# A change to a kernel

A Trainium2 kernel in raw Bass for eight cores. Each change is traced through the code before it is run; then its result is given, and at the end why.

## The inputs

From the reference program:

~~~python
D_MODEL = 1024
BATCH = 8
SEQ = 2048
DEPTH = 1
DEC_BATCH = 128
DEC_SEQ = 1
PAST_LEN = 16384
PAGE_SIZE = 128
D_CONV = D_MODEL
CONV_WIDTH = 31
D_POOL = D_MODEL
POOL_WINDOWS = (2, 4, 8, 16)
POOL_GROUPS = len(POOL_WINDOWS)
POOL_GW = D_POOL // POOL_GROUPS
POOL_MAX = 16
D_FF = ((8 * D_MODEL // 3 + 127) // 128) * 128
N_MOD = 9
D_IN = 2 * D_CONV + D_POOL + 2 * D_MODEL
DN_ALPHA = (2.0 * DEPTH) ** 0.25
DN_BETA = (8.0 * DEPTH) ** -0.25
FFN_RES = 0.5
LN_EPS = 1e-5
kernel_name = "gated_conv_pool_macaron_decoder_step"
def setup_inputs(seed: int = 0) -> dict:
    key = jax.random.key(seed)
    ks = jax.random.split(key, 32)
    f32 = jnp.float32
    def nrm(k, shape, scale):
        return jax.random.normal(k, shape, f32) * scale
    def gain(k, shape):
        return 1.0 + 0.05 * jax.random.normal(k, shape, f32)
    L = DEPTH
    return {
        "x_prompt": nrm(ks[0], (BATCH, SEQ, D_MODEL), 1.0),
        "x_sample": nrm(ks[1], (DEC_BATCH, DEC_SEQ, D_MODEL), 1.0),
        "state_conv": nrm(ks[2], (L, DEC_BATCH, CONV_WIDTH - 1, D_CONV), 0.5),
        "state_pool": nrm(ks[3], (L, DEC_BATCH, POOL_MAX - 1, D_POOL), 1.0),
        "c_prompt": nrm(ks[4], (BATCH, D_MODEL), 1.0),
        "c_sample": nrm(ks[5], (DEC_BATCH, D_MODEL), 1.0),
        "w_ada": nrm(ks[6], (L, D_MODEL, N_MOD * D_MODEL), 0.5 * D_MODEL ** -0.5),
        "b_ada": nrm(ks[7], (L, N_MOD * D_MODEL), 0.01),
        "ffn1_w_in": nrm(ks[8], (L, D_MODEL, 2 * D_FF), D_MODEL ** -0.5),
        "ffn1_w_out": nrm(ks[9], (L, D_FF, D_MODEL), DN_BETA * D_FF ** -0.5),
        "ln1_g": gain(ks[10], (L, D_MODEL)),
        "ln1_b": nrm(ks[11], (L, D_MODEL), 0.02),
        "w_in": nrm(ks[12], (L, D_MODEL, D_IN), D_MODEL ** -0.5),
        "conv_w": nrm(ks[13], (L, CONV_WIDTH, D_CONV), CONV_WIDTH ** -0.5),
        "conv_b": nrm(ks[14], (L, D_CONV), 0.02),
        "conv_ln_g": gain(ks[15], (L, D_CONV)),
        "conv_ln_b": nrm(ks[16], (L, D_CONV), 0.02),
        "w_conv_out": nrm(ks[17], (L, D_CONV, D_MODEL), D_CONV ** -0.5),
        "pool_w": nrm(ks[18], (L, POOL_GROUPS, POOL_GW, POOL_GW), POOL_GW ** -0.5),
        "pool_scale": 1.0 + 0.1 * jax.random.normal(ks[19], (L, D_POOL), f32),
        "w_pool_out": nrm(ks[20], (L, D_POOL, D_MODEL), D_POOL ** -0.5),
        "w_out": nrm(ks[21], (L, D_MODEL, D_MODEL), DN_BETA * D_MODEL ** -0.5),
        "ln2_g": gain(ks[22], (L, D_MODEL)),
        "ln2_b": nrm(ks[23], (L, D_MODEL), 0.02),
        "ffn2_w_in": nrm(ks[24], (L, D_MODEL, 2 * D_FF), D_MODEL ** -0.5),
        "ffn2_w_out": nrm(ks[25], (L, D_FF, D_MODEL), DN_BETA * D_FF ** -0.5),
        "ln3_g": gain(ks[26], (L, D_MODEL)),
        "ln3_b": nrm(ks[27], (L, D_MODEL), 0.02),
    }
~~~

## The kernel

This version passes the check below. Parts that the changes do not touch are left out, as marked.

~~~python
import numpy as np
from contextlib import ExitStack
import concourse.bass as bass
import concourse.mybir as mybir
from concourse.bass_utils import run_bass_kernel_spmd
F32 = mybir.dt.float32
BF16 = mybir.dt.bfloat16
AF = mybir.ActivationFunctionType
ALU = mybir.AluOpType
AX = mybir.AxisListType
D = 1024
KC = 8
DFF = 2816
FC = 22
NP = 1024
SW = 16
EPS = 1e-5
ALPHA = 2.0 ** 0.25
EPS_DN = EPS / (ALPHA * ALPHA)
# ... lines 20 to 33 stand in the diff
class Grp:
    def __init__(self, name, w, nb):
        self.name = name
        self.W = w
        self.NB = nb
        self.tiles = [(c, nb) for c in range(0, w, nb)]
        self.nt = len(self.tiles)
        self.s = w > NP
# ... lines 42 to 53 left out
def rect(x):
# ... lines 55 to 59 left out
    p0, f0 = divmod(x.offset, row)
    hi = f0 + 1
    for st, n in dims[1:]:
        hi += st * (n - 1)
    return (x.tensor.name, p0, p0 + dims[0][1], f0 * es, hi * es)
class Sched:
    ENGS = ("pe", "act", "dve", "pool", "sp")
# ... lines 67 to 71 left out
    def add(self, eng, fn, reads=(), writes=(), dma_sem=None, n_dma=0):
        deps = []
        seen = set()
        op = Op(eng, fn, deps)
        def push(o):
            if id(o) not in seen:
                seen.add(id(o))
                deps.append(o)
        rr = [rect(x) for x in reads]
        ww = [rect(x) for x in writes]
        for n, p0, p1, b0, b1 in rr:
            for r in self.rec.get(n, ()):
                if r[5] and r[0] < p1 and p0 < r[1] and r[2] < b1 and b0 < r[3]:
                    push(r[4])
        for n, p0, p1, b0, b1 in ww:
            keep = []
            for r in self.rec.get(n, ()):
                if r[0] < p1 and p0 < r[1] and r[2] < b1 and b0 < r[3]:
                    push(r[4])
                    if p0 <= r[0] and r[1] <= p1 and b0 <= r[2] and r[3] <= b1:
                        continue
                keep.append(r)
            self.rec[n] = keep
        if dma_sem is not None:
            c = self.dma_counts.get(dma_sem, 0) + 16 * n_dma
            self.dma_counts[dma_sem] = c
            op.dma_sem = dma_sem
            op.dma_val = c
        for n, p0, p1, b0, b1 in rr:
            lst = self.rec.setdefault(n, [])
            if dma_sem is None:
                lst[:] = [r for r in lst if r[5] or r[4].eng != eng or r[4].dma_sem is not None
                          or (r[0], r[1], r[2], r[3]) != (p0, p1, b0, b1)]
            lst.append((p0, p1, b0, b1, op, False))
        for n, p0, p1, b0, b1 in ww:
            self.rec.setdefault(n, []).append((p0, p1, b0, b1, op, True))
        self.ops[eng].append(op)
        self.all_ops.append(op)
        return op
# ... lines 111 to 123 left out
    def emit(self, eng, handle, prog_sems, dma_sems):
        waited = {}
        for op in self.ops[eng]:
            need = {}
            for d in op.deps:
                if d.dma_sem is not None:
                    key, val, sem = ("dma", d.dma_sem), d.dma_val, dma_sems[d.dma_sem]
# ... lines 131 to 139 left out
            ins = op.fn(handle)
            if op.marked:
                ins.then_inc(prog_sems[eng], 1)
class Background:
    def __init__(self):
        self.gens = []
    def add(self, g):
        self.gens.append(g)
    def step(self, n=1):
        for _ in range(n):
            while self.gens:
# ... lines 151 to 155 left out
    def drain(self):
        while self.gens:
            self.step()
def build_program():
    nc = bass.Bass("TRN2", target_bir_lowering=False)
    S = Sched()
    bg = Background()
    def din(name, shape):
        return nc.dram_tensor(name, list(shape), F32, kind="ExternalInput").ap()
    def dout(name, shape):
        return nc.dram_tensor(name, list(shape), F32, kind="ExternalOutput").ap()
    def dscr(name, shape, dt):
        return nc.dram_tensor(name, list(shape), dt, kind="Internal").ap()
    x_d = {"a": din("x_a", [KC, 128, GA.W]), "b": din("x_b", [KC, 128, GB.W])}
    sconv = din("sconv", [SW, 30, D])
    spool = din("spool", [SW, 15, D])
    sconvT = din("sconvT", [KC, 128, SW * 30])
    spoolT = din("spoolT", [KC, 128, SW * 15])
    c_all = din("c_all", [128, KC * 17])
    w_ada = din("w_ada", [18, 128, SLOT])
    ba_d = din("b_ada", [128, 72])
    pv_d = din("pvec", [128, 80])
    ffn_in_w = [din("ffn1_w_in", [11, 128, SLOT]), din("ffn2_w_in", [11, 128, SLOT])]
    ffn_out_w = [din("ffn1_w_out", [KC, 128, FC * 128]), din("ffn2_w_out", [KC, 128, FC * 128])]
    w_in = din("w_in", [10, 128, SLOT])
    w_co = din("w_conv_out", [2, 128, SLOT])
    w_po = din("w_pool_out", [2, 128, SLOT])
# ... lines 183 to 189 stand in the diff
    invc_d = din("invc", [128, 64])
    y_d = {"a": dout("y_a", [KC, 128, NP + SW]), "b": dout("y_b", [KC, 128, NP])}
    ncp_d = dout("ncp", [128, KC * 32])
    npp_d = dout("npp", [128, KC * NQ * UH])
    gls_d = dout("gls_o", [128, KC * SW])
    ups_d = dout("ups_o", [128, KC * SW])
    ncs_d = dout("ncs", [SW, 29, D])
    nps_d = dout("nps", [SW, 14, D])
# ... lines 198 to 212 stand in the diff
        cws = sb("cws", [128, KC, 31])
# ... lines 214 to 220 stand in the diff
        VS = sb("VS", [128, NG * (GHAL + NM)], BF16)
        ring = sb("ring", [128, NSLOT, SLOT], BF16)
        scr = [sb("scr0", [128, GA.W]), sb("scr1", [128, GA.W])]
# ... lines 224 to 230 stand in the diff
        gls = sb("gls", [128, KC, SW])
        ups = sb("ups", [128, KC, SW])
        ctx = sb("ctx", [128, KC, SW])
# ... lines 234 to 256 stand in the diff
        def dma(eng, sem, pairs, reads, writes, **kw):
            SEMS.setdefault(sem, None)
            def fn(e):
                ins = None
                for (dst, src) in pairs:
                    ins = e.dma_start(out=dst, in_=src, **kw)
                    ins.then_inc(SEMS[sem], 16)
                return ins
            return S.add(eng, fn, reads=reads, writes=writes, dma_sem=sem, n_dma=len(pairs))
        def dk(name, i):
            return (name, 0, 1, i, i + 1)
        def aps(*xs):
            return [x for x in xs if not isinstance(x, (int, float))]
        def act(out, in_, func, bias=0.0, scale=1.0):
            S.add("act", lambda e: e.activation(out=out, in_=in_, func=func, bias=bias, scale=scale),
                  reads=[in_] + aps(bias, scale), writes=[out])
        def tt(out, in0, in1, op, eng="dve"):
            S.add(eng, lambda e: e.tensor_tensor(out=out, in0=in0, in1=in1, op=op), reads=[in0, in1], writes=[out])
        def stt(out, in0, scalar, in1, op0, op1):
            S.add("dve", lambda e: e.scalar_tensor_tensor(out=out, in0=in0, scalar=scalar, in1=in1, op0=op0, op1=op1),
                  reads=[in0, in1] + aps(scalar), writes=[out])
        def tsc(out, in0, s1, s2, op0, op1):
            S.add("dve", lambda e: e.tensor_scalar(out=out, in0=in0, scalar1=s1, scalar2=s2, op0=op0, op1=op1),
                  reads=[in0] + aps(s1, s2), writes=[out])
        def cpy(out, in_, eng="dve"):
            S.add(eng, lambda e: e.tensor_copy(out=out, in_=in_), reads=[in_], writes=[out])
        def mset(out, v, eng="dve"):
            S.add(eng, lambda e: e.memset(out, v), writes=[out])
        def pb(b, g):
            return ps[:, 3 * b:3 * b + g.nt, 0:g.NB]
        def pbs(b):
            return ps[:, 3 * b + 2, 328:344]
        def P3(ap, g):
            return ap.rearrange("p (t n) -> p t n", n=g.NB)
        def mm(outs, lhs, rhs, nk, order=None, mid=None):
            order = list(range(nk)) if order is None else list(order)
            for i, k in enumerate(order):
                lt, rt = lhs(k), rhs(k)
                if mid is not None and i == nk // 2:
                    mid()
                def fn(e, i=i, lt=lt, rt=rt):
                    ins = None
                    for o, c0, n in outs:
                        ins = e.matmul(o, lt, rt[:, c0:c0 + n], start=(i == 0), stop=(i == nk - 1))
                    return ins
                S.add("pe", fn, reads=[lt] + [rt[:, c0:c0 + n] for _, c0, n in outs], writes=[o for o, _, _ in outs])
# ... lines 303 to 305 left out
        def wblock(src, n=SLOT, key=()):
# ... lines 307 to 322 left out
        class Feed:
            def __init__(self, g, src, name, order, c0=0, n=None, slots=None, sem="xi"):
                n = g.W if n is None else n
                self.args = (g, src, name, order, c0, n, sem)
# ... lines 327 to 329 left out
            def load(self):
                g, src, name, order, c0, n, sem = self.args
                if self.at < len(order):
# ... lines 333 to 335 left out
                    dma("sp", sem + str(i), [(ap, src[oc][:, c0:c0 + n])], [dk(name, oc)], [ap])
# ... lines 337 to 342 left out
        def ada_block(i):
# ... lines 344 to 346 left out
            def fn(e):
                ins = None
                for m in range(4):
                    for k in range(KC):
                        ins = e.matmul(ps[:, bank, m * 17:(m + 1) * 17], v[:, k, m * 128:(m + 1) * 128], cT[:, k, :],
# ... lines 352 to 354 left out
            pieces = [(2 * i, 2, 0), (8 + 2 * i, 2, 34)] if i < 4 else [(4 * i, 4, 0)]
            for idx, n, o in pieces:
                src = ps[:, bank, o:o + n * 17].rearrange("p (m t) -> p m t", t=17)
# ... lines 358 to 360 left out
                if m in (1, 4, 7):
                    stt(dst, src, 1.0, bb, ALU.add, ALU.add)
                elif m in gate_f:
                    stt(dst, src, gate_f[m], bb, ALU.mult, ALU.add)
                else:
                    tt(dst, src, bb, ALU.add)
        def h_main(g, c, src, mb, eng):
            hh = h_t[g.name]
            if eng == "dve":
                tsc(hh[:, c, 0:NP], src[:, 0:NP], modp(mb + 1, c), modp(mb, c), ALU.mult, ALU.add)
            else:
                act(hh[:, c, 0:NP], src[:, 0:NP], AF.Identity, bias=modp(mb, c), scale=modp(mb + 1, c))
        def h_samp(g, c, src, mb):
            if g.s:
                hh = h_t[g.name]
                t = ts[:, 4 + c % 2, :]
                tt(t, src[:, NP:NP + SW], mods(mb + 1, c), ALU.mult)
                tt(hh[:, c, NP:NP + SW], t, mods(mb, c), ALU.add)
        def setup():
            dma("sp", "s_c", [(cin[:, :, :], c_all.rearrange("p (c t) -> p c t", t=17))], [], [cin[:, :, :]])
            dma("sp", "s_p", [(baT[:, :], ba_d[:, :]), (pT[:, :], pv_d[:, :])], [], [baT[:, :], pT[:, :]])
            for i in range(4):
                o = VB[:, 2 * i * GA.W:(2 * i + 2) * GA.W].rearrange("p (c n) -> p c n", c=2)
                dma("sp", "s_x%d" % i, [(o, x_d["a"][2 * i:2 * i + 2].rearrange("c p n -> p c n"))], [], [o])
            mset(ones_bf[:, :], 1.0 / D)
            mset(epsT[:, 0:1], EPS)
            mset(epsT[:, 1:2], EPS_DN)
            mset(h_t["a"][:, :, NP + SW:GA.W], 0.0)
            act(cT[:, :, :], cin[:, :, :], AF.Silu)
            for m, f in gate_f.items():
                b = baT[:, m * 8:(m + 1) * 8]
                S.add("dve", lambda e, b=b, f=f: e.tensor_scalar_mul(out=b, in0=b, scalar1=f), reads=[b], writes=[b])
            for i in range(4):
                ada_block(i)
                for c in (2 * i, 2 * i + 1):
# ... lines 396 to 415 stand in the diff
            for c in range(KC):
                h_main(GB, c, f.got[c], 0, "act")
                f.load()
                yield
        def sample_loads(src, n):
            o = VS[:, 0:2 * KC * n].bitcast(F32).rearrange("p (c n) -> p c n", n=n)
            dma("sp", "sx%d" % n, [(o, src.rearrange("c p n -> p c n"))], [], [o])
            return o
        def sample_conv_state(buf, c):
            a3 = buf[:, c, :].rearrange("p (s k) -> p s k", k=30)
            w = cws[:, c, 0:30].unsqueeze(1).to_broadcast([128, SW, 30])
            tt(a3, a3, w, ALU.mult)
            o = ctx[:, c, :]
            S.add("dve", lambda e: e.tensor_reduce(out=o, in_=a3, axis=AX.X, op=ALU.add), reads=[a3], writes=[o])
            b = pv("conv_b", c)
            S.add("dve", lambda e: e.tensor_scalar_add(out=o, in0=o, scalar1=b), reads=[o, b], writes=[o])
        def sample_pool_state(buf, c):
# ... lines 433 to 435 left out
            S.add("dve", lambda e: e.tensor_reduce(out=o, in_=a3, axis=AX.X, op=ALU.add), reads=[a3], writes=[o])
            if w > 2:
                S.add("dve", lambda e: e.tensor_scalar_mul(out=o, in0=o, scalar1=1.0 / w), reads=[o], writes=[o])
        def fold_loads():
            o = VS[:, FO:FO + SLOT].bitcast(F32)
            dma("sp", "s_pw", [(o, pool_w[:, :])], [], [o])
        def fold_scale():
            o = VS[:, FO:FO + SLOT].bitcast(F32)
            for i in range(8):
                f = 0.5 if i < 2 else 1.0
                tsc(poolw[:, i // 2, i % 2, :], o[:, i * 256:(i + 1) * 256], pv("pscale", i), f, ALU.mult, ALU.mult)
        def fold_src(half):
            o = 0 if half else FO
            return VS[:, o:o + SLOT]
        def fold_weight(half):
            dma("pool", "s_wp%d" % half, [(fold_src(half), w_po[half])], [], [fold_src(half)], max_dma_last_dim=8192)
        def fold_step(n):
# ... lines 453 to 455 left out
            gi, ic = divmod(c, 2)
            bk = ps[:, 6 + c % 2, :]
            def fn(e):
                ins = None
                for j in range(2):
                    ins = e.matmul(bk, poolw[:, gi, j, ic * 128:(ic + 1) * 128], wsrc[:, 2 * gi + j, :], start=(j == 0), stop=(j == 1))
# ... lines 462 to 484 left out
        def resid(g, pp, samp, oc, gm, x, r0=0, n=None, sums=True):
            n = g.W if n is None else n
            first, last = oc == 0, oc == KC - 1
            hh = h_t[g.name]
            v = chunk(VB, g, oc)[:, r0:r0 + n]
            nt, nb = pp.shape[1], pp.shape[2]
# ... lines 491 to 507 left out
            sq = scr[oc % 2][:, r0:r0 + n]
            act(sq, v, AF.Square)
            def later():
# ... lines 511 to 513 left out
                for i, a in ((0, v), (1, sq)):
                    acc = lnsum(g, i, r0, n)
                    src = held_first[0][i] if held_first[0] is not None else acc
# ... lines 517 to 542 left out
        def ln_stats(g, c0, n):
# ... lines 544 to 546 left out
            def st(e):
# ... lines 548 to 551 left out
        def finish_stats(p6, p7, ms, rs_):
            act(ms, p6, AF.Copy)
            act(rs_, p6, AF.Square)
            tt(rs_, p7, rs_, ALU.subtract)
# ... lines 556 to 558 left out
        def gen_ln(g, gname, bname, mod, dst, dname, tiles=None):
            tiles = g.tiles if tiles is None else tiles
# ... lines 561 to 565 left out
            ms, rs_ = mean_sb[:, r0:r0 + rn], rstd_sb[:, r0:r0 + rn]
# ... lines 567 to 571 left out
            for k in range(KC + 2):
                if mod is not None and k >= 2:
                    h_samp(g, k - 2, xs[k - 2], mod)
                if k < KC:
                    v = chunk(VB, g, k)[:, r0:r0 + rn]
                    tt(v, v, ms, ALU.subtract)
                    stt(v, v, pv(gname, k), rs_, ALU.mult, ALU.mult)
                c = k - 1
                if 0 <= c < KC:
                    v = chunk(VB, g, c)[:, r0:r0 + rn]
                    if mod is None:
                        act(v, v, AF.Identity, bias=pv(bname, c))
                        nn = min(rn, (NP + SW if g.s else NP) - r0)
                        dma("sp", "yo%d" % c, [(dst[c][:, r0:r0 + nn], v[:, 0:nn])], [v[:, 0:nn]], [dk(dname, c)])
                    else:
                        xs[c] = v
                        act(v, v, AF.Identity, bias=pv(bname, c))
                        dma("sp", "xo%d" % c, [(dst[c], v)], [v], [dk(dname, c)])
                        h_main(g, c, v, mod, "act")
                yield
        def pieces(b, g, c0, c1):
            out = []
            while c0 < c1:
                t, o = divmod(c0, g.NB)
                n = min(c1 - c0, g.NB - o)
                out.append((ps[:, 3 * b + t, o:o + n], c0, n))
                c0 += n
            return out
# ... lines 600 to 602 left out
        def mixer(g, x1name, x1src):
            first = g is GA
            hh = h_t[g.name]
            hrhs = lambda k: hh[:, k, :]
            def pooled(c):
                return pool3[:, c * g.W:(c + 1) * g.W]
            def siluln(c):
                return chunk(VS, g, c)
            def merged(c):
                return pool3[:, c * g.W:(c + 1) * g.W]
# ... lines 613 to 624 stand in the diff
                    ws[0] = wblock(w_in[2 + c // 4])
                    ws[1] = wblock(w_in[c // 4])
                o = (c % 4) * 128
                z = scr[c % 2][:, 0:g.W]
                for b in (0, 1):
                    v = sl(ws[b], KC, 512)
                    mm(bank(b, g), lambda k, v=v, o=o: v[:, k, o:o + 128], hrhs, KC)
                    if b == 0:
                        act(P3(z, g), pb(0, g), AF.Sigmoid)
                        if c > 0:
                            bg.step(1)
                st = glst[:, c % 2, :]
                if g.s:
                    n1 = 2 * g.NB
                    tt(st[:, 0:n1].rearrange("p (t n) -> p t n", n=g.NB), ps[:, 3:5, 0:g.NB], z[:, 0:n1].rearrange("p (t n) -> p t n", n=g.NB), ALU.mult)
                    tt(st[:, n1:NP], ps[:, 5, 0:NP - n1], z[:, n1:NP], ALU.mult)
# ... lines 641 to 678 stand in the diff
            gb_w = [wblock(w_in[8]), wblock(wp_dr[0], key=[wpk(0)])]
            if first:
                for b in range(2):
                    mset(UPQ[:, 3 * b, :, 0:UH], 0.0)
            for i, c in enumerate(UORD):
                gi = c // 2
                w = POOL_W[gi]
                us = ublk[c // 4]
                v = sl(us, KC, 512)
                o = (c % 4) * 128
                b = i % 2
                mm(bank(b, g), lambda k, v=v, o=o: v[:, k, o:o + 128], hrhs, KC)
                U, P, Q = UPQ[:, 3 * b], UPQ[:, 3 * b + 1], UPQ[:, 3 * b + 2]
# ... lines 692 to 700 stand in the diff
                act(uhalo[:, c, :, :], U[:, :, NM:UR], AF.Copy)
# ... lines 702 to 737 stand in the diff
                v = sl(s, KC, 512)
                cc = oc % 4
                mm(bank(0, g), lambda k: v[:, k, cc * 128:(cc + 1) * 128], hrhs, KC)
# ... lines 741 to 773 stand in the diff
                stt(csb[:, :, :], gls[:, :, :], 1.0, cws[:, :, 30:31].to_broadcast([128, KC, SW]), ALU.mult, ALU.mult)
                tt(csb[:, :, :], csb[:, :, :], ctx[:, :, :], ALU.add)
                cpy(sbf[:, :, 0, :], csb[:, :, :])
                tt(sbf[:, :, 1, :], csb[:, :, :], csb[:, :, :], ALU.mult)
                so = ps[:, 7, 0:32]
                def fn(e):
                    ins = None
                    for c in range(KC):
                        ins = e.matmul(so, ones_bf[:, :], sbf[:, c].rearrange("p a n -> p (a n)"), start=(c == 0), stop=(c == KC - 1))
                    return ins
                S.add("pe", fn, reads=[sbf[:, :, :, :], ones_bf[:, :]], writes=[so])
                t0, t1 = ts[:, 0, :], ts[:, 1, :]
                cpy(t0, so[:, 0:16])
                tt(t1, t0, t0, ALU.mult)
                tt(t1, so[:, 16:32], t1, ALU.subtract)
                rstd_of(t1, 0)
                yield
                b3 = lambda t: t.unsqueeze(1).to_broadcast([128, KC, SW])
                p3 = lambda nm: pT[:, PV[nm] * 8:PV[nm] * 8 + 8].unsqueeze(2).to_broadcast([128, KC, SW])
                cs = csb[:, :, :]
                tt(cs, cs, b3(t0), ALU.subtract)
                tt(cs, cs, b3(t1), ALU.mult)
                tt(cs, cs, p3("cln_g"), ALU.mult)
                tt(cs, cs, p3("cln_b"), ALU.add)
                so2 = VS[:, 0:KC * g.W].rearrange("p (c n) -> p c n", n=g.W)[:, :, NP:NP + SW]
                act(so2, cs, AF.Silu)
# ... lines 800 to 802 left out
            def gated(w_g0, wy, rhs_fn, order, gate_b, w0=None):
                for half in range(2):
                    s_g, s_y = w0 if w0 and half == 0 else (wblock(w_in[w_g0 + half]), wy(half))
                    vy = sl(s_y, KC, 512)
                    for cc in range(4):
                        oc = half * 4 + cc
# ... lines 809 to 834 left out
        def tail(g, f, gm, src, name):
# ... lines 836 to 854 left out
            for part, (r0, rn) in enumerate(parts):
                feed = feeds[part]
                for oc in range(KC):
                    v = wsl[oc].rearrange("p (k n) -> p k n", n=128)
                    bk = 3 * (oc % 2) + part if part < 2 else (2, 5, 0, 3, 1, 4)[oc % 6]
# ... lines 860 to 960 left out
        S.finalize()
        prog_sems = {k: es.enter_context(nc.semaphore("prog_" + k)) for k in Sched.ENGS}
        for n in list(SEMS):
            SEMS[n] = es.enter_context(nc.semaphore("d_" + n))
        with nc.Block() as block:
            @block.tensor
            def _(e):
                S.emit("pe", e, prog_sems, SEMS)
            @block.scalar
            def _(e):
                S.emit("act", e, prog_sems, SEMS)
            @block.vector
            def _(e):
                S.emit("dve", e, prog_sems, SEMS)
            @block.gpsimd
            def _(e):
                S.emit("pool", e, prog_sems, SEMS)
            @block.sync
            def _(e):
                S.emit("sp", e, prog_sems, SEMS)
                for n, total in S.dma_counts.items():
                    e.wait_ge(SEMS[n], total)
# ... lines 983 to 998 stand in the diff
    return np.ascontiguousarray(w.reshape(k // 128, 128, n // cw, cw).transpose(2, 1, 0, 3).reshape(n // cw, 128, (k // 128) * cw))
def _tile_ffn(w):
    a = w.reshape(KC, 128, 2, 11, 256).transpose(3, 1, 0, 2, 4)
    return np.ascontiguousarray(a.reshape(11, 128, SLOT))
def _fm(v):
    return np.ascontiguousarray(v.reshape(-1, 128).T)
def make_in_maps(x_prompt, x_sample, state_conv, state_pool, c_prompt, c_sample,
                 w_ada, b_ada, ffn1_w_in, ffn1_w_out, ln1_g, ln1_b,
                 w_in, conv_w, conv_b, conv_ln_g, conv_ln_b, w_conv_out,
                 pool_w, pool_scale, w_pool_out, w_out, ln2_g, ln2_b,
                 ffn2_w_in, ffn2_w_out, ln3_g, ln3_b):
    f = lambda a: np.ascontiguousarray(np.asarray(a, dtype=np.float32))
    mask, bones, invc = _consts()
# ... lines 1012 to 1025 stand in the diff
    order = []
    for i in range(4):
        order += [2 * i, 2 * i + 1, 8 + 2 * i, 8 + 2 * i + 1]
    order += list(range(16, 72))
    wa = wa[:, cols[order].reshape(-1)]
    pw = f(pool_w)[0].transpose(0, 2, 1).reshape(4, 2, 128, 256).transpose(2, 0, 1, 3).reshape(128, 2048)
    shared = {
        "w_ada": _tile_w(wa, 512), "b_ada": _fm(f(b_ada)[0]), "pvec": np.ascontiguousarray(pvec),
        "ffn1_w_in": _tile_ffn(f(ffn1_w_in)[0]), "ffn2_w_in": _tile_ffn(f(ffn2_w_in)[0]),
        "ffn1_w_out": _tile_w(f(ffn1_w_out)[0], 128), "ffn2_w_out": _tile_w(f(ffn2_w_out)[0], 128),
        "w_in": _tile_w(f(w_in)[0], 512), "w_conv_out": _tile_w(f(w_conv_out)[0], 512),
# ... lines 1037 to 1043 stand in the diff
    sc, sp = f(state_conv)[0], f(state_pool)[0]
    cp, cs = f(c_prompt), f(c_sample)
    in_maps = []
    for i in range(8):
        m = dict(shared)
        xg = xp[i].reshape(2, NM, NQ, KC, 128).transpose(0, 3, 4, 2, 1).reshape(2, KC, 128, NP)
        sl = slice(16 * i, 16 * i + 16)
        xa = np.zeros((KC, 128, GA.W), np.float32)
        xa[:, :, 0:NP] = xg[0]
        xa[:, :, NP:NP + SW] = xs[sl, 0, :].T.reshape(KC, 128, SW)
        m["x_a"] = xa
        m["x_b"] = np.ascontiguousarray(xg[1])
        m["sconv"] = np.ascontiguousarray(sc[sl])
        m["spool"] = np.ascontiguousarray(sp[sl])
        m["sconvT"] = np.ascontiguousarray(sc[sl].transpose(2, 0, 1).reshape(KC, 128, SW * 30))
        m["spoolT"] = np.ascontiguousarray(sp[sl].transpose(2, 0, 1).reshape(KC, 128, SW * 15))
        call = np.concatenate([cp[i:i + 1], cs[sl]], axis=0)
        m["c_all"] = np.ascontiguousarray(call.T.reshape(KC, 128, 17).transpose(1, 0, 2).reshape(128, KC * 17))
        in_maps.append(m)
    return in_maps
def kernel(**inputs):
# ... lines 1065 to 1068 left out
    res = run_bass_kernel_spmd(nc, in_maps, core_ids=list(range(8)))
    R = res.results
    yp, ys, ncp, npp, ncs, nps = [], [], [], [], [], []
    for i in range(8):
        r = R[i]
        ya, yb = r["y_a"], r["y_b"]
# ... lines 1075 to 1084 stand in the diff
        nps.append(np.concatenate([r["nps"], u1], axis=1))
    c = lambda a: np.ascontiguousarray(a).astype(np.float32)
    return (c(np.stack(yp, axis=0)), c(np.concatenate(ys, axis=0)), c(np.stack(ncp, axis=0)[None]),
            c(np.stack(npp, axis=0)[None]), c(np.concatenate(ncs, axis=0)[None]), c(np.concatenate(nps, axis=0)[None]))
~~~

## The check

Each version is built for the chip and then run in the instruction-level simulator with its race detector on. The run must end, and the outputs must be finite and agree with the reference within bounds. A version can fail by a data race, a semaphore race, a deadlock, NaN or inf, wrong values, a read of memory that it has not written, or a refusal by the build. The simulator fills memory that was never written with NaN and refuses most reads of bytes that still belong to an earlier tile. The race detector takes semaphore waits and drains, with what follows from them, as order. Queue order serves between TensorE's matmuls and transposes, except in the row-tile case below; on another engine it does not order a compute instruction's write after an earlier compute instruction's read, whatever the distance. It also counts as data races, when nothing orders them, two engines on one PSUM bank and 32-partition quadrant, reads included; two matmuls from different row tiles of one tiling mode into one bank and quadrant; and two Pool instructions in which different Q7 cores both read or both write the same 16 partitions, the cores being counted from each operand's start partition. A wait on an engine's compute instruction covers its earlier compute instructions. Most reads of SBUF or PSUM bytes last written under another tensor's name are refused, padding included.

## Change 1, to the kernel above

~~~diff
--- before.py
+++ after.py
@@ -20,14 +20,15 @@
 POOL_W = (2, 4, 8, 16)
 NSLOT = 4
 SLOT = 4096
-NQ = 4
-NM = 256
-NG = 32
-ND = 9
-GHAL = 8
-UH = 6
+NQ = 8
+NM = 128
+NG = 64
+ND = 5
+GHAL = 4
+UH = 4
 UR = UH + NM
-NTOEP = 7
+NTOEP = 12
+TW = ND * 128
 FO = 4352
 PV = {n: i for i, n in enumerate(
     ["ln1_g", "ln1_b", "ln2_g", "ln2_b", "ln3_g", "ln3_b", "conv_b", "cln_g", "cln_b", "pscale"])}
@@ -183,7 +184,7 @@
     w_o = din("w_out", [2, 128, SLOT])
     pool_w = din("pool_w", [128, 2048])
     cws_d = din("conv_ws", [128, KC * 31])
-    cwv_d = din("conv_wv", [128, NG * 36])
+    cwv_d = din("conv_wv", [128, NG * ND * NQ])
     cpv_d = din("conv_pv", [128, 3 * NG])
     mask_d = din("mask", [128, 128])
     bo_d = din("bones", [128, 128])
@@ -198,15 +199,14 @@
     xr_d = {(n, i): dscr("xr%d%s" % (i, n), [KC, 128, g.W], F32)
             for n, g in (("a", GA), ("b", GB)) for i in (1, 2)}
     wp_dr = dscr("wp_dr", [2, 128, SLOT], BF16)
-    tp_dr = dscr("tp_dr", [NG, 128, 36 * 32], BF16)
+    tp_dr = dscr("tp_dr", [NG // 2, 128, 2 * TW], BF16)
     es = ExitStack()
     with es:
         def sb(name, shape, dt=F32):
             return es.enter_context(nc.sbuf_tensor(name, list(shape), dt))
         ones_bf = sb("ones_bf", [128, 128], BF16)
         bones = sb("bones_sb", [128, 128], BF16)
-        mask = sb("mask_sb", [128, 32, 4], BF16)
-        cwv = sb("cwv", [128, NG, 36], BF16)
+        mask = sb("mask_sb", [128, 128 // NQ, NQ], BF16)
         cpv = sb("cpv", [128, 3, NG])
         pT = sb("pT", [128, 80])
         baT = sb("baT", [128, 72])
@@ -214,7 +214,7 @@
         modT = sb("modT", [128, 72, 17])
         cin = sb("cin", [128, KC, 17])
         cT = sb("cT", [128, KC, 17], BF16)
-        invc = sb("invc_sb", [128, 4, 4, 4])
+        invc = sb("invc_sb", [128, 4, NQ, 16 // NQ])
         epsT = sb("epsT", [128, 2])
         h_t = {"a": sb("hA", [128, KC, GA.W], BF16), "b": sb("hB", [128, KC, GB.W], BF16)}
         VB = sb("VB", [128, KC * GA.W])
@@ -224,7 +224,7 @@
         XS = sb("XS", [128, 3, GA.W])
         mean_sb = sb("mean_sb", [128, GA.W])
         rstd_sb = sb("rstd_sb", [128, GA.W])
-        R = sb("R", [128, 22976], BF16)
+        R = sb("R", [128, 23072], BF16)
         poolw = sb("poolw", [128, 4, 2, 256], BF16)
         ghalo = sb("ghalo", [128, NG, GHAL], BF16)
         uhalo = sb("uhalo", [128, KC, NQ, UH])
@@ -234,23 +234,24 @@
         mpv = sb("mpv", [128, KC, SW])
         csb = sb("csb", [128, KC, SW])
         sbf = sb("sbf", [128, KC, 2, SW], BF16)
-        ncp_sb = sb("ncp_sb", [128, KC, NQ, 8])
+        ncp_sb = sb("ncp_sb", [128, KC, NQ, 32 // NQ])
         ts = sb("ts", [128, 6, SW])
         ps = es.enter_context(nc.psum_tensor("ps", [128, 8, 512], F32))
         def hid(g, j):
             return R[:, j * g.W:(j + 1) * g.W]
         pool3 = R[:, 0:8352]
-        UPQ = R[:, 8352:8352 + 12576].bitcast(F32).rearrange("p (b q n) -> p b q n", b=6, q=NQ)
-        glst = R[:, 20928:22976].rearrange("p (s n) -> p s n", s=2)
-        scb = R[:, 20928:21952].rearrange("p (t a n) -> p t a n", t=2, a=2)
-        slst = R[:, 18848:22944].rearrange("p (s g n) -> p s g n", s=4, g=4)
+        UPQ = R[:, 8352:8352 + 12672].bitcast(F32).rearrange("p (b q n) -> p b q n", b=6, q=NQ)
+        glst = R[:, 21024:23072].rearrange("p (s n) -> p s n", s=2)
+        scb = R[:, 21024:22048].rearrange("p (t a n) -> p t a n", t=512 // NM, a=2)
+        slst = R[:, 18848:22944].rearrange("p (s g n) -> p s g n", s=4, g=NQ)
         GP = VS[:, :].rearrange("p (g n) -> p g n", n=GHAL + NM)
-        tst = VS[:, 0:7 * 1152].rearrange("p (s n) -> p s n", n=1152)
+        tst = VS[:, 0:6 * 2 * TW].rearrange("p (s n) -> p s n", n=2 * TW)
+        cwv = h_t["b"][:, :, :].rearrange("p c n -> p (c n)")[:, 0:NG * ND * NQ].rearrange("p (g n) -> p g n", g=NG)
         conv = VB[:, 0:8192].rearrange("p (g n) -> p g n", n=NM)
         sqc = [scr[i // 2][:, (i % 2) * 512:(i % 2) * 512 + 512] for i in range(4)]
         xs_bf = XS[:, :, :].rearrange("p s n -> p (s n)").bitcast(BF16)
-        toep = [xs_bf[:, i * 1152:(i + 1) * 1152] for i in range(5)] + [
-            poolw[:, :, :, :].rearrange("p a b n -> p (a b n)")[:, 0:1152], cwv[:, :, :].rearrange("p g n -> p (g n)")]
+        pw_bf = poolw[:, :, :, :].rearrange("p a b n -> p (a b n)")
+        toep = [xs_bf[:, i * TW:(i + 1) * TW] for i in range(9)] + [pw_bf[:, i * TW:(i + 1) * TW] for i in range(3)]
         def chunk(base, g, c):
             return base[:, c * g.W:(c + 1) * g.W]
         SEMS = {}
@@ -396,20 +397,21 @@
                     h_main(GA, c, chunk(VB, GA, c), 0, "dve")
                     h_samp(GA, c, chunk(VB, GA, c), 0)
         def consts_early():
-            dma("pool", "s_w", [(mask[:, :, :], mask_d.rearrange("p (c q) -> p c q", q=4)),
-                                (cwv[:, :, :], cwv_d.rearrange("p (g n) -> p g n", n=36))],
+            dma("pool", "s_w", [(mask[:, :, :], mask_d.rearrange("p (c q) -> p c q", q=NQ)),
+                                (cwv[:, :, :], cwv_d.rearrange("p (g n) -> p g n", g=NG))],
                 [], [mask[:, :, :], cwv[:, :, :]])
             dma("sp", "s_k", [(cws[:, :, :], cws_d.rearrange("p (c k) -> p c k", k=31)),
                               (cpv[:, :, :], cpv_d.rearrange("p (r g) -> p r g", g=NG)),
-                              (invc[:, :, :, :], invc_d.rearrange("p (g q m) -> p g q m", g=4, q=4))],
+                              (invc[:, :, :, :], invc_d.rearrange("p (g q m) -> p g q m", g=4, q=NQ))],
                 [], [cws[:, :, :], cpv[:, :, :], invc[:, :, :, :]])
         def consts_late():
             dma("pool", "s_v", [(bones[:, :], bo_d[:, :])], [], [bones[:, :]])
         def build_toep(gi):
-            o = tst[:, gi % 7, :]
-            tt(o.rearrange("p (d c q) -> p d c q", d=ND, q=4), mask[:, :, :].unsqueeze(1).to_broadcast([128, ND, 32, 4]),
-               cwv[:, gi, :].rearrange("p (d q) -> p d q", q=4).unsqueeze(2).to_broadcast([128, ND, 32, 4]), ALU.mult)
-            dma("sp", "tw%d" % (gi % 7), [(tp_dr[gi], o)], [o], [dk("tp_dr", gi)])
+            o = tst[:, gi % 6, :]
+            n = 128 // NQ
+            tt(o.rearrange("p (d c q) -> p d c q", c=n, q=NQ), mask[:, :, :].unsqueeze(1).to_broadcast([128, 2 * ND, n, NQ]),
+               cwv[:, 2 * gi:2 * gi + 2, :].rearrange("p g (d q) -> p (g d) q", q=NQ).unsqueeze(2).to_broadcast([128, 2 * ND, n, NQ]), ALU.mult)
+            dma("sp", "tw%d" % (gi % 6), [(tp_dr[gi], o)], [o], [dk("tp_dr", gi)])
         def gen_h0b():
             f = Feed(GB, x_d["b"], "x_b", list(range(KC)), slots=[XS[:, 0, 0:GB.W], XS[:, 1, 0:GB.W]])
             f.fill()
@@ -613,12 +615,13 @@
             mset(GP[:, :, 0:GHAL], 0.0) if first else cpy(GP[:, :, 0:GHAL], ghalo[:, :, :])
             def glu_move(c):
                 st = glst[:, c % 2, :]
-                pairs = [(GP[:, 4 * c + i, GHAL:], st[32 * i:32 * i + 32, :].rearrange("c (q m) -> c q m", q=NQ)) for i in range(4)]
-                dma("sp", "gr%d" % (c % 2), pairs, [st], [GP[:, 4 * c:4 * c + 4, GHAL:]])
+                n = 128 // NQ
+                pairs = [(GP[:, NQ * c + i, GHAL:], st[n * i:n * i + n, :].rearrange("c (q m) -> c q m", q=NQ)) for i in range(NQ)]
+                dma("sp", "gr%d" % (c % 2), pairs, [st], [GP[:, NQ * c:NQ * c + NQ, GHAL:]])
             def tload(gi):
                 if gi < NG:
                     o = toep[gi % NTOEP]
-                    dma("sp", "tl%d" % (gi % NTOEP), [(o, tp_dr[gi])], [dk("tp_dr", gi)], [o])
+                    dma("sp", "tl%d" % (gi % NTOEP), [(o, tp_dr[gi // 2][:, (gi % 2) * TW:(gi % 2 + 1) * TW])], [dk("tp_dr", gi // 2)], [o])
             ws = {}
             for c in range(KC):
                 if c % 4 == 0:
@@ -641,38 +644,33 @@
                     tt(gls[:, c, :], pbs(1), z[:, NP:NP + SW], ALU.mult)
                 else:
                     tt(P3(st, g), pb(1, g), P3(z, g), ALU.mult)
-                    tt(ncp_sb[:, c, :, :], pb(1, g).rearrange("p t (q n) -> p (t q) n", n=NM)[:, :, NM - 8:NM],
-                       z.rearrange("p (q n) -> p q n", n=NM)[:, :, NM - 8:NM], ALU.mult)
+                    tt(ncp_sb[:, c, :, :], pb(1, g).rearrange("p t (q n) -> p (t q) n", n=NM)[:, :, NM - 32 // NQ:NM],
+                       z.rearrange("p (q n) -> p q n", n=NM)[:, :, NM - 32 // NQ:NM], ALU.mult)
                 glu_move(c)
-                if c < NTOEP:
-                    tload(c)
+                for t in range(12 * c // 8, 12 * (c + 1) // 8):
+                    tload(t)
                 bg.step(1)
             bg.drain()
             s1, s2 = mean_sb[:, 0:512], rstd_sb[:, 0:512]
+            UG = 512 // NM
             def conv_unit(u):
                 bk = 6 + u % 2
-                def cmm(e):
-                    ins = None
-                    for t in range(2):
-                        gi = 2 * u + t
-                        for d in range(ND):
-                            ins = e.matmul(ps[:, bk, t * NM:(t + 1) * NM], toep[gi % NTOEP][:, d * 128:(d + 1) * 128],
-                                           GP[:, gi, GHAL - d:GHAL - d + NM], start=(d == 0), stop=(d == ND - 1))
-                    return ins
-                S.add("pe", cmm, reads=[toep[(2 * u + t) % NTOEP] for t in range(2)] + [GP[:, 2 * u:2 * u + 2, :]],
-                      writes=[ps[:, bk, :]])
-                tload(2 * u + NTOEP)
-                tload(2 * u + NTOEP + 1)
+                for t in range(UG):
+                    gi = UG * u + t
+                    mm([(ps[:, bk, t * NM:(t + 1) * NM], 0, NM)], lambda d, gi=gi: toep[gi % NTOEP][:, d * 128:(d + 1) * 128],
+                       lambda d, gi=gi: GP[:, gi, GHAL - d:GHAL - d + NM], ND)
+                for t in range(UG):
+                    tload(UG * u + t + NTOEP)
                 sq = sqc[u % 4]
-                for t in range(2):
-                    gi = 2 * u + t
+                for t in range(UG):
+                    gi = UG * u + t
                     act(conv[:, gi, :], ps[:, bk, t * NM:(t + 1) * NM], AF.Identity, bias=cpv[:, 0, gi:gi + 1])
-                    act(sq[:, t * NM:(t + 1) * NM], ps[:, bk, t * NM:(t + 1) * NM], AF.Square, bias=cpv[:, 0, gi:gi + 1])
+                cu = lambda w: conv[:, UG * w:UG * w + UG, :].rearrange("p t n -> p (t n)")
+                act(sq, cu(u), AF.Square)
                 if u == 0:
                     return
-                cu = lambda w: conv[:, 2 * w:2 * w + 2, :].rearrange("p t n -> p (t n)")
-                l2 = lambda a: a.rearrange("p (t n) -> p t n", t=2)
-                last = u == NG // 2 - 1
+                l2 = lambda a: a.rearrange("p (t n) -> p t n", t=UG)
+                last = u == NG // UG - 1
                 for acc, cur, z0, eng, i in ((s1, cu(u), cu(0), "dve", 0), (s2, sq, sqc[0], "dve", 1)):
                     tt(scb[:, :, i, :] if last else l2(acc), l2(z0 if u == 1 else acc), l2(cur), ALU.add, eng=eng)
             ublk = {1: wblock(w_in[5]), 0: wblock(w_in[4])}
@@ -692,9 +690,19 @@
                 if not first:
                     act(U[:, :, 0:UH], uhalo[:, c, :, :], AF.Copy)
                 if g.s:
-                    for q in range(NQ):
-                        for ap, cc, n in pieces(b, g, q * NM, (q + 1) * NM):
-                            act(U[:, q, UH + cc - q * NM:UH + cc - q * NM + n], ap, AF.Copy)
+                    for t, nb in g.tiles:
+                        cc, end = t, min(t + nb, NP)
+                        while cc < end:
+                            q, m = divmod(cc, NM)
+                            src = ps[:, 3 * b + t // nb, cc - t:]
+                            nq = (end - cc) // NM if m == 0 else 0
+                            if nq:
+                                act(U[:, q:q + nq, UH:UR], src[:, 0:nq * NM].rearrange("p (q n) -> p q n", n=NM), AF.Copy)
+                                cc += nq * NM
+                            else:
+                                n = min(NM - m, end - cc)
+                                act(U[:, q, UH + m:UH + m + n], src[:, 0:n], AF.Copy)
+                                cc += n
                     act(ups[:, c, :], pbs(b), AF.Copy)
                 else:
                     act(U[:, :, UH:UR], pb(b, g).rearrange("p t (q n) -> p (t q) n", n=NM), AF.Copy)
@@ -702,36 +710,38 @@
                 pl = pooled(c)
                 pl4 = pl[:, 0:NP].rearrange("p (q n) -> p q n", n=NM)
                 if w == 2:
-                    tt(pl4[:, 1:4], U[:, 0:3, UH:UR], U[:, 1:4, UH:UR], ALU.subtract)
-                    tt(pl4[:, 0], U[:, 3, UH - 1:UR - 1], U[:, 0, UH:UR], ALU.subtract)
+                    tt(pl4[:, 1:NQ], U[:, 0:NQ - 1, UH:UR], U[:, 1:NQ, UH:UR], ALU.subtract)
+                    tt(pl4[:, 0], U[:, NQ - 1, UH - 1:UR - 1], U[:, 0, UH:UR], ALU.subtract)
                     if first:
                         mset(pl4[:, 0, 0:1], 0.0)
                     if g.s:
                         tt(pl[:, NP:NP + SW], mpv[:, c, :], ups[:, c, :], ALU.subtract)
                 else:
-                    tt(P[:, 1:4, 2:UR], U[:, 1:4, 2:UR], U[:, 0:3, 2:UR], ALU.add)
-                    tt(P[:, 0, 2:UR], U[:, 0, 2:UR], U[:, 3, 1:UR - 1], ALU.add)
-                    tt(Q[:, 2:4, 3:UR], P[:, 2:4, 3:UR], P[:, 0:2, 3:UR], ALU.add)
-                    tt(Q[:, 0:2, 3:UR], P[:, 0:2, 3:UR], P[:, 2:4, 2:UR - 1], ALU.add)
+                    def wsum(o, a, lo, sh):
+                        tt(o[:, sh:NQ, lo:UR], a[:, sh:NQ, lo:UR], a[:, 0:NQ - sh, lo:UR], ALU.add)
+                        tt(o[:, 0:sh, lo:UR], a[:, 0:sh, lo:UR], a[:, NQ - sh:NQ, lo - 1:UR - 1], ALU.add)
+                    wsum(P, U, 1, 1)
+                    wsum(Q, P, 2, 2)
                     Sb = Q
                     if w >= 8:
-                        tt(P[:, :, 4:UR], Q[:, :, 4:UR], Q[:, :, 3:UR - 1], ALU.add)
+                        wsum(P, Q, 3, 4)
                         Sb = P
                     if w >= 16:
-                        tt(Q[:, :, UH:UR], P[:, :, UH:UR], P[:, :, UH - 2:UR - 2], ALU.add)
+                        tt(Q[:, :, UH:UR], P[:, :, UH:UR], P[:, :, UH - 1:UR - 1], ALU.add)
                         Sb = Q
                     stt(pl4, Sb[:, :, UH:UR], 1.0 / w, U[:, :, UH:UR], ALU.mult, ALU.subtract)
                     if first:
-                        t16 = ts[:, 2, :].rearrange("p (q m) -> p q m", q=4)
-                        tt(t16, Sb[:, :, UH:UH + 4], invc[:, gi], ALU.mult)
-                        tt(pl4[:, :, 0:4], t16, U[:, :, UH:UH + 4], ALU.subtract)
+                        nm = 16 // NQ
+                        t16 = ts[:, 2, :].rearrange("p (q m) -> p q m", q=NQ)
+                        tt(t16, Sb[:, :, UH:UH + nm], invc[:, gi], ALU.mult)
+                        tt(pl4[:, :, 0:nm], t16, U[:, :, UH:UH + nm], ALU.subtract)
                     if g.s:
                         stt(pl[:, NP:NP + SW], ups[:, c, :], 1.0 / w - 1.0, mpv[:, c, :], ALU.mult, ALU.add)
                 if i > 0:
                     conv_unit(2 * i - 2)
                     conv_unit(2 * i - 1)
-            conv_unit(NG // 2 - 2)
-            conv_unit(NG // 2 - 1)
+            conv_unit(NG // UG - 2)
+            conv_unit(NG // UG - 1)
             if first:
                 cpy(ghalo[:, :, :], GP[:, :, NM:NM + GHAL])
             def gate_mm(oc, s):
@@ -741,33 +751,35 @@
                 act(P3(scr[oc % 2][:, 0:g.W], g), pb(0, g), AF.Tanh, scale=0.5)
             def conv_stats(e):
                 ins = None
-                for t in range(2):
-                    ins = e.matmul(ps[:, 6, :], bones[:, :], scb[:, t].rearrange("p a n -> p (a n)"), start=(t == 0), stop=(t == 1))
+                for t in range(UG):
+                    ins = e.matmul(ps[:, 6, 0:2 * NM], bones[:, :], scb[:, t].rearrange("p a n -> p (a n)"), start=(t == 0), stop=(t == UG - 1))
                 return ins
             ms, rsd = mean_sb[:, 512:512 + NM], rstd_sb[:, 512:512 + NM]
             def conv_norm():
-                S.add("pe", conv_stats, reads=[scb[:, :, :, :], bones[:, :]], writes=[ps[:, 6, :]])
-                finish_stats(ps[:, 6, 0:NM], ps[:, 6, NM:512], ms, rsd)
+                S.add("pe", conv_stats, reads=[scb[:, :, :, :], bones[:, :]], writes=[ps[:, 6, 0:2 * NM]])
+                finish_stats(ps[:, 6, 0:NM], ps[:, 6, NM:2 * NM], ms, rsd)
                 rstd_of(rsd, 0)
             def gen_convln():
                 conv_norm()
                 yield
-                b2 = lambda a: a.unsqueeze(1).to_broadcast([128, 2, NM])
-                for k in range(NG // 2 + 1):
-                    if k < NG // 2:
-                        cu = conv[:, 2 * k:2 * k + 2, :]
+                b2 = lambda a: a.unsqueeze(1).to_broadcast([128, UG, NM])
+                nch = 128 // NQ
+                for k in range(NG // UG + 1):
+                    if k < NG // UG:
+                        cu = conv[:, UG * k:UG * k + UG, :]
                         tt(cu, cu, b2(ms), ALU.subtract)
                         tt(cu, cu, b2(rsd), ALU.mult)
                     u = k - 1
                     if u >= 0:
                         c = u // 2
-                        for t in range(2):
-                            gi = 2 * u + t
-                            act(slst[:, c % 4, gi % 4, :], conv[:, gi, :], AF.Silu, bias=cpv[:, 2, gi:gi + 1], scale=cpv[:, 1, gi:gi + 1])
+                        for t in range(UG):
+                            gi = UG * u + t
+                            act(slst[:, c % 4, gi % NQ, :], conv[:, gi, :], AF.Silu, bias=cpv[:, 2, gi:gi + 1], scale=cpv[:, 1, gi:gi + 1])
                         if u % 2 == 1:
                             s_ = slst[:, c % 4]
                             d_ = siluln(c)[:, 0:NP]
-                            dma("sp", "sw%d" % (c % 4), [(d_[32 * i:32 * i + 32, :].rearrange("c (q m) -> c q m", q=NQ), s_[:, i, :]) for i in range(4)], [s_], [d_])
+                            dma("sp", "sw%d" % (c % 4), [(d_[nch * i:nch * i + nch, :].rearrange("c (q m) -> c q m", q=NQ), s_[:, i, :])
+                                                         for i in range(NQ)], [s_], [d_])
                     yield
             bg.add(gen_convln())
             def gen_sample_conv():
@@ -983,16 +995,16 @@
     return nc
 _NC_CACHE = {}
 def _consts():
-    mask = np.zeros((128, 32, 4), np.float32)
+    mask = np.zeros((128, 128 // NQ, NQ), np.float32)
     bones = np.zeros((128, 128), np.float32)
     for p in range(128):
-        mask[p, p // 4, :] = 1.0
-        bones[p, p % 4::4] = 1.0 / D
-    invc = np.zeros((128, 4, 4, 4), np.float32)
+        mask[p, p // NQ, :] = 1.0
+        bones[p, p % NQ::NQ] = 1.0 / D
+    invc = np.zeros((128, 4, NQ, 16 // NQ), np.float32)
     for g, w in enumerate(POOL_W):
-        for q in range(4):
-            for m in range(4):
-                invc[:, g, q, m] = 1.0 / min(w, 4 * m + q + 1)
+        for q in range(NQ):
+            for m in range(16 // NQ):
+                invc[:, g, q, m] = 1.0 / min(w, NQ * m + q + 1)
     return mask.reshape(128, 128), bones, invc.reshape(128, 64)
 def _tile_w(w, cw):
     k, n = w.shape
@@ -1012,14 +1024,14 @@
     pvec = np.concatenate([_fm(f(v)[0]) for v in
                            (ln1_g, ln1_b, ln2_g, ln2_b, ln3_g, ln3_b, conv_b, conv_ln_g, conv_ln_b, pool_scale)], axis=1)
     cw = f(conv_w)[0]
-    V = np.zeros((32, 4, NG, ND, 4), np.float32)
-    for p in range(4):
+    V = np.zeros((128 // NQ, NQ, NG, ND, NQ), np.float32)
+    for p in range(NQ):
         for d in range(ND):
-            for q in range(4):
-                k = 30 - 4 * d - q + p
+            for q in range(NQ):
+                k = 30 - NQ * d - q + p
                 if 0 <= k <= 30:
-                    V[:, p, :, d, q] = cw[k].reshape(NG, 32).T
-    poly = lambda v: np.repeat(f(v)[0].reshape(NG, 32).T, 4, axis=0)
+                    V[:, p, :, d, q] = cw[k].reshape(NG, 128 // NQ).T
+    poly = lambda v: np.repeat(f(v)[0].reshape(NG, 128 // NQ).T, NQ, axis=0)
     cpv = np.concatenate([poly(conv_b), poly(conv_ln_g), poly(conv_ln_b)], axis=1)
     wa = f(w_ada)[0]
     cols = np.arange(9 * D).reshape(72, 128)
@@ -1037,7 +1049,7 @@
         "w_pool_out": _tile_w(f(w_pool_out)[0], 512), "w_out": _tile_w(f(w_out)[0], 512),
         "pool_w": np.ascontiguousarray(pw),
         "conv_ws": np.ascontiguousarray(cw.reshape(31, KC, 128).transpose(2, 1, 0).reshape(128, KC * 31)),
-        "conv_wv": np.ascontiguousarray(V.reshape(128, NG * 36)), "conv_pv": np.ascontiguousarray(cpv),
+        "conv_wv": np.ascontiguousarray(V.reshape(128, NG * ND * NQ)), "conv_pv": np.ascontiguousarray(cpv),
         "mask": mask, "bones": bones, "invc": invc,
     }
     xp, xs = f(x_prompt), f(x_sample)
@@ -1075,10 +1087,10 @@
         yg = np.stack([ya[:, :, 0:NP], yb], axis=0).reshape(2, KC, 128, NQ, NM)
         yp.append(yg.transpose(0, 4, 3, 1, 2).reshape(2 * NP, D))
         ys.append(ya[:, :, NP:NP + SW].reshape(D, SW).T[:, None, :])
-        t = r["ncp"].reshape(128, KC, NQ, 8).transpose(3, 2, 1, 0).reshape(32, D)
+        t = r["ncp"].reshape(128, KC, NQ, 32 // NQ).transpose(3, 2, 1, 0).reshape(32, D)
         ncp.append(t[2:])
-        t = r["npp"].reshape(128, KC, NQ, UH).transpose(3, 2, 1, 0).reshape(4 * UH, D)
-        npp.append(t[4 * UH - 15:])
+        t = r["npp"].reshape(128, KC, NQ, UH).transpose(3, 2, 1, 0).reshape(NQ * UH, D)
+        npp.append(t[NQ * UH - 15:])
         g1 = r["gls_o"].reshape(128, KC, SW).transpose(2, 1, 0).reshape(SW, 1, D)
         u1 = r["ups_o"].reshape(128, KC, SW).transpose(2, 1, 0).reshape(SW, 1, D)
         ncs.append(np.concatenate([r["ncs"], g1], axis=1))
~~~

### Trace

**Step 1. Hunks in order.**
- Constants: NQ 8, NM 128, NG 64, ND 5, GHAL 4, UH 4, NTOEP 12, TW 640.
- `cwv_d` becomes 2560 wide. `tp_dr` becomes 32 pair blocks of 1280.
- `mask` becomes [128,16,8]. The `cwv` buffer goes, and `cwv` becomes a view of `h_t["b"]`.
- `invc`, `ncp_sb`, `R`, `UPQ`, `glst`, `scb`, `slst`, `tst` and `toep` are reshaped.
- `consts_early` and `build_toep` now handle a pair of groups, with semaphores `tw0..5`.
- `glu_move` makes 8 moves per chunk. `tload` takes half of a pair block, with semaphores `tl0..11`.
- `ncp` slice and the tload schedule change.
- `conv_unit`: four groups per unit; one whole-bank PE op becomes `mm` per group; the Square now reads SBUF.
- U copies merge, window sums become `wsum`, and the last conv units move to `NG // UG`.
- `conv_stats` uses 256 columns of bank 6. `gen_convln` is regrouped.
- - Host: mask, bones, invc, V, poly, ncp and npp.

**Step 2. Convolution algebra.** Input phase p at block m-d and output phase q give lag 8d+q-p, and `k = 30 - NQ * d - q + p` is 30 minus that lag. At d=4 the lag spans 25 to 39, so lag 30 is reached. At d=5 the smallest lag is 33, so five blocks suffice. The rhs start `GHAL - d` is 0 at d=4, inside the halo. The algebra holds.

**Step 3. Sizes.** `pool3` of 8352 gives GA.W = 1044.
- UPQ: 6·8·132·2 = 12672, ending at 21024; glst ends at 23072, the new size of R.
- scb: 4·2·128 = 1024, ending at 22048. slst: 4·8·128 = 4096, ending at 22944.
- VS stays 64·132 = 8448; tst takes 6·1280 = 7680.
- toep: 9·640 = 5760 of 6264 in XS, and 3·640 = 1920 of 2048 in poolw.
- cwv: 2560 of hB's 8192.

SBUF shrinks, since cwv's own 2304 bytes per partition go and less than 1 KiB is added. All views fit.

**Step 4. Does cwv in hB survive until `build_toep` reads it?** Its writer is the `s_w` DMA; `h_main(GB, c, ...)` in `gen_h0b` overwrites the same bytes. Both go through `S.add` under one tensor name, so no race arises. A wrong value would need `gen_h0b` to be issued before the last `build_toep`. The calling lines are left out, as is the range of the `build_toep` loop, which must be 32 and not NG. No verdict is drawn from either.

**Step 5. Toeplitz ring.** The schedule `range(12*c//8, 12*(c+1)//8)` gives 0; 1,2; 3; 4,5; 6; 7,8; 9; 10,11: twelve loads. Unit 0 reads slots 0..3 and then loads groups 12..15 into slots 0..3, each waiting on the matmuls that read it. Unit 7 reads groups 28..31, in slots 4..7, and reloads them with 40..43. Unit 15 reads 60..63 and its loads stop at `gi < NG`. The ring closes.

**Step 6. Pooling.** `wsum(P,U,1,1)` reads U from column 0; `wsum(Q,P,2,2)` reads P from 1; `wsum(P,Q,3,4)` reads Q from 2; w=16 reads P from `UH - 1` = 3. Every column was written first. The merged U copies for GA: the first tile takes two whole rows and 92 columns; the second 36, two rows and 56; the third 72 and two rows, reaching 1024. The host's npp takes the last 15 of 32. These values agree.

**Step 7. PSUM in `conv_unit`.** The old code issued one op with `writes=[ps[:, bk, :]]`, so every reader of the bank waited for the last matmul of the unit. The new code is

`mm([(ps[:, bk, t * NM:(t + 1) * NM], 0, NM)], ...)`

for t=0..3, and `mm` adds one op per matmul with `writes=[o for o, _, _ in outs]`, a 512-byte range. Accumulation is sound: group t's `start` clears bits over the bank, but group t-1 is complete and its data stays.

Question: what does the first reader wait for? `act(conv[:, gi, :], ps[:, bk, t * NM:(t + 1) * NM], ...)` with u=0, t=0 reads bank 6, bytes 0..511 of that bank. `add` pushes a dependency only if `r[2] < b1 and b0 < r[3]`. The newest recorded write at those bytes is the d=4 matmul of t=0, as each matmul replaces the record of the one before it. Group 1 writes bytes 512..1023, which do not overlap. So ACT waits on PE's fifth matmul of the unit and on nothing later from PE.

PE has no wait on this ACT read before groups 1, 2 and 3, as `conv_unit` adds their matmuls before it; and ACT has no wait on them: their ranges do not meet the range that ACT reads. PE therefore writes columns 128..511 of bank 6 while ACT reads columns 0..127, over all four quadrants.

**Step 8. Can something else order the two?** ACT's other inputs and targets are `cpv` and `conv`; in unit 0 the latter brings at most older work. Groups 1..3 wait on the `tl1..tl3` loads and on GP, neither of which follows from this ACT read. The Trainium skill's PSUM page says that two engines on one bank and quadrant collide whether or not they touch the same bytes, and that guarding must go by bank and quadrant, not by address.

Does `rect` widen a PSUM range to its bank? Five of its lines are left out, but the printed end returns `f0 * es, hi * es`, plain bytes, from the access pattern. Nothing printed widens them. Elsewhere the printed code keeps each `mm` output group in banks of its own, or writes a whole bank in one op, so it never needed widening.

**Step 9. Reuse of the bank.** Unit 2's group 0 writes bank 6 columns 0..127 and waits only for unit 0's ACT read of those columns, not for its reads of 128..511. The `mm(bank(b, g), ...)` in between uses banks 0..5 and waits on older ACT copies. That is a second unordered pair, of the same kind.

**Step 10. The rest.** `conv_stats` writes bank 6 columns 0..255. It needs `scb`, which follows unit 15's Square and so all earlier ACT reads of bank 6. In `finish_stats` the DVE read of `p7` follows ACT's `rs_`. Both are ordered. In `gen_convln` the slot `gi % NQ` runs 0..7 over two units per chunk, and eight moves of 16 partitions fill `siluln(c)`. No fault there.

**Step 11. Weighing.** The finding of steps 7 and 8 holds from the first conv unit of the first mixer: ACT's read of quarter 0 and PE's writes of quarters 1..3 share a bank with no order. Step 9 adds a second pair. The unseen callers of `build_toep` and an unseen widening in `rect` are the remaining doubts. The forecast is a PSUM bank conflict between TensorE and ScalarE, reported as a data race.

Verdict before the run: it fails with a data race (chance of passing: 14 in 100).

### Result

The version failed with a data race.

~~~text
PsumBankConflict: PSUM bank conflict (core 0): Activation READ(ps) and the earlier PE WRITE(ps) both use PSUM bank 6, partitions 0-31, and nothing orders them: the earlier instruction is PE instruction #3710 and engine Activation is only synchronized with PE instructions through #3695.
Prior Instruction I-4049 :  PE Matmult out=[dt.float32@ps_set+3456:[[4096, 128], [1, 128]]] in=[dt.bfloat16@VS_set+396:[[8448, 128], [1, 128]], dt.bfloat16@XS_set+2432:[[6264, 128], [1, 128]]] start_tensor_calc=False stop_tensor_calc=True tile_size=(128, 128) tile_position=(0, 0)  update:S[prog_pe]++1
Current Instruction I-10733 : ACT Activation out=[dt.float32@VB_set:[[8352, 128], [1, 128]]] in=[dt.float32@ps_set+3072:[[4096, 128], [1, 128]], dt.float32@cpv_set:[[192, 128], [1, 1]], 1, 0] func=ActivationFunctionType.Identity  update:S[prog_act]++1
~~~

## Trying a fix

Step 7 found this. `ps_set+3456` is bank 6, column 384: group 3's last matmul, #3710. ACT reads `ps_set+3072`, group 0, ordered only through #3695, fifteen matmuls earlier. One whole-bank PE op per unit supplies the missing order and also closes step 9's pair.

~~~diff
--- before.py
+++ after.py
@@ -656,8 +656,14 @@
             def conv_unit(u):
                 bk = 6 + u % 2
-                for t in range(UG):
-                    gi = UG * u + t
-                    mm([(ps[:, bk, t * NM:(t + 1) * NM], 0, NM)], lambda d, gi=gi: toep[gi % NTOEP][:, d * 128:(d + 1) * 128],
-                       lambda d, gi=gi: GP[:, gi, GHAL - d:GHAL - d + NM], ND)
+                def cmm(e):
+                    ins = None
+                    for t in range(UG):
+                        gi = UG * u + t
+                        for d in range(ND):
+                            ins = e.matmul(ps[:, bk, t * NM:(t + 1) * NM], toep[gi % NTOEP][:, d * 128:(d + 1) * 128],
+                                           GP[:, gi, GHAL - d:GHAL - d + NM], start=(d == 0), stop=(d == ND - 1))
+                    return ins
+                S.add("pe", cmm, reads=[toep[(UG * u + t) % NTOEP] for t in range(UG)] + [GP[:, UG * u:UG * u + UG, :]],
+                      writes=[ps[:, bk, :]])
                 for t in range(UG):
                     tload(UG * u + t + NTOEP)
~~~

Every ACT read of the bank now waits for the unit's twentieth matmul, and the op two units later waits for all four ACT reads. The op waits for four `tl` loads at once; twelve slots still close the ring, and no space is added. What the first fault may have hidden is step 4's doubt, the life of `cwv` in `h_t["b"]`, and any wrong value in the new layout. Passing is likelier than not. Chance of passing: 77 in 100.

The patched version passed the check.

The run confirms the whole-bank declaration as a cure, and shows no second fault that this check finds; the patched version was not run on a chip. It orders slightly more than the fault asks: a unit's first matmul now waits for all four `tl` loads, so the change's split into one op per matmul, and the overlap of early groups with later loads, are given up.

## Why change 1 failed

The deciding rule is in the message and on the Trainium skill's PSUM page: two engines conflict by bank and quadrant, whatever the columns, while `add` orders only byte ranges that meet. Before change 1 `writes=[ps[:, bk, :]]` in one op per unit gave the wider order.

A chip run is not run here. The PSUM page measures such overlaps as `PSUM_COLLISION` with mostly wrong read data, so wherever the two accesses overlap on a chip, its results would suffer too.

The trace in hindsight. The forecast was right; steps 7 and 8 decided it.

Two side claims are false. Step 1 says that `consts_early` now handles a pair of groups; only `build_toep` does, and `consts_early` still loads all groups at once. Step 8: "or writes a whole bank in one op"; the op with `writes=[so]` writes 32 columns of bank 7 (`ps[:, 7, 0:32]`).

The failing run settles step 8's doubt about the left-out lines of `rect`: ACT was not synchronized with the later groups, so no widening to the bank happens. Step 9's second pair follows from the printed code but the message does not name it; the patched version does not have it. Step 4 left the unseen callers of `build_toep` open; the patched version's pass shows that they gave no fault in the simulator.

To carry over. When one op that declared a whole PSUM bank is split into ops that declare column ranges, check that any two accesses to one bank and quadrant from different engines, reads included, are still ordered one way or the other. A dependency tracker that compares byte ranges alone does not give that order where the ranges do not meet.
